# A change to a kernel

A Trainium2 kernel in raw Bass. Each change is traced through the code before it is run; then its result is given, and at the end why.

## The inputs

From the reference program:

~~~python
D_MODEL = 1024
BATCH = 1
SEQ = 512
DEPTH = 1
NSA_HEADS = 16
NSA_KV_GROUPS = 2
NSA_HEADS_PER_GROUP = NSA_HEADS // NSA_KV_GROUPS
NSA_HEAD_DIM = 64
CMP_BLOCK = 32
CMP_STRIDE = 16
CMP_HIDDEN = 256
SLC_BLOCK = 64
SLC_TOPN = 16
WINDOW = 512
Q_BLOCK = 128
ROPE_THETA = 500000.0
ROPE_DIM = NSA_HEAD_DIM // 4
FORCED_SCORE = 1.0e4
RET_HEADS = 8
RET_KEY_DIM = 64
RET_VAL_DIM = 128
RET_CHUNK = 128
RET_ROPE_THETA = 10000.0
D_FF = 2816
EPS = 1e-6
GN_EPS = 1e-5
NEG_INF = -1e30
NSA_Q_W = NSA_HEADS * NSA_HEAD_DIM
NSA_KV_W = NSA_KV_GROUPS * NSA_HEAD_DIM
NSA_GATE_W = 3 * NSA_HEADS
RET_QK_W = RET_HEADS * RET_KEY_DIM
RET_V_W = RET_HEADS * RET_VAL_DIM
IN_WIDTHS = (NSA_Q_W, NSA_KV_W, NSA_KV_W, NSA_KV_W, NSA_KV_W, NSA_KV_W, NSA_KV_W,
             NSA_GATE_W, RET_QK_W, RET_QK_W, RET_V_W, RET_V_W, 2 * D_MODEL)
D_IN = sum(IN_WIDTHS)
CHUNK = 64
D_MIX = D_MODEL
DIFF_HEADS = 4
DIFF_QK_DIM = 64
DIFF_V_DIM = 2 * DIFF_QK_DIM
DIFF_WIDTH = DIFF_HEADS * DIFF_V_DIM
def setup_inputs(seed=0):
    out = dict(first_inputs(seed))
    for name, value in second_inputs(seed + 1).items():
        if name != "x":
            out[name + "_2"] = value
    return out
def setup_inputs(seed=0):
    import zlib
    import numpy as np
    out = dict(_drawn_inputs(seed))
    spreads = {}
    factors = {'ffn1_norm': 5.458,
     'mix_norm': 4.074,
     'cmp_pos_emb': 3.727,
     'ret_gn_gain': 8.0,
     'ffn2_norm': 7.522,
     'final_norm': 2.933,
     'rel_bias_2': 3.162,
     'ada_b_2': 4.879,
     'norm_g_2': 3.673,
     'diff_q_norm_2': 8.0,
     'diff_k_norm_2': 8.0,
     'diff_lambda_2': 5.944,
     'diff_sub_norm_2': 4.576,
     'mla_q_a_norm_2': 8.0,
     'mla_kv_a_norm_2': 8.0,
     'w_uq_2': 3.551,
     'w_uk_2': 3.914,
     'mla_q_norm_2': 8.0,
     'mla_k_norm_2': 8.0}
    for name, (base, spread) in spreads.items():
        noise = np.random.default_rng([zlib.crc32(name.encode()), seed]).standard_normal(out[name].shape)
        drawn = base * np.exp(spread * noise) if base else spread * noise
        out[name] = __import__('jax').numpy.asarray(drawn.astype(out[name].dtype))
    for name, factor in factors.items():
        out[name] = (out[name] * factor).astype(out[name].dtype)
    return out
~~~

## The kernel

This version passes the check below. Parts that the changes do not touch are left out, as marked.

~~~python
from contextlib import ExitStack
import math
import numpy as np
import concourse.bass as bass
from concourse import mybir
F32 = mybir.dt.float32
F32R = mybir.dt.float32r
BF16 = mybir.dt.bfloat16
I32 = mybir.dt.int32
ALU = mybir.AluOpType
ACT = mybir.ActivationFunctionType
AX = mybir.AxisListType.X
P = 128
S = 512
D = 1024
KD = D // P
NT = S // P
# ... lines 18 to 23 left out
HEADS = 16
GROUPS = 2
DH = 64
NCMP = (S - 32) // 16 + 1
NCP = 32
NROW = 2 * NCP
RH = 8
SCALE = DH ** -0.5
# ... lines 32 to 52 left out
G_C, G_ADAB, G_MOD, G_EPS, G_GNEPS, G_MISC, G_RST = 64, 72, 96, 124, 125, 126, 132
# ... lines 54 to 56 left out
def constants():
# ... lines 58 to 85 left out
    for rep in range(4):
        for i, b in enumerate(STEP_BUCKET):
# ... lines 88 to 95 left out
    decay = np.where(d[None] >= 0, np.exp(np.maximum(d, 0)[None] * lg[:, None, None]), 0.0) * SCALE
    return c, decay.astype(np.float32)
def build(nc, A, out):
    ctx = ExitStack()
    with ctx:
        ctx.enter_context(nc.allow_non_contiguous_dma(reason="short vectors of one number a feature"))
        names = {}
        def sem(name):
            if name not in names:
                names[name] = ctx.enter_context(nc.semaphore(name))
            return names[name]
        base = [16512]
        def at(name, shape, dt, offset=None):
            size = int(np.prod(shape[1:])) * 4
            if offset is None:
                offset = base[0]
                base[0] += (size + 31) // 32 * 32
            assert offset + size <= 229344, (name, offset + size)
# ... lines 114 to 120 stand in the diff
        xg = at("xg", [P, KD, S], F32, base[0] - KD * S * 4)
        w_raw = [at(f"w_raw{i}", [P, 2048], F32) for i in range(2)]
        w_hi = [at(f"w_hi{i}", [P, 2048], F32R) for i in range(2)]
        w_lo = [at(f"w_lo{i}", [P, 2048], F32R) for i in range(2)]
# ... lines 125 to 142 left out
        swapped = [at(f"swapped{i}", [P, S], F32, ARENA + kb * KB) for i, kb in enumerate((94, 27, 90, 32))]
# ... lines 144 to 153 left out
        qT = at("qT", [P, KD, S], F32, N0)
        kv_c = at("kv_c", [P, 2, S], F32, N0 + 16 * KB)
        kv_s = at("kv_s", [P, 2, S], F32, N0 + 20 * KB)
        kz = at("kz", [P, 2, GROUPS, S], F32, N0 + 24 * KB)
        mask = at("mask", [P, S], F32, N0 + 32 * KB)
        vtok = at("vtok", [P, NT, 256], F32, N0 + 40 * KB)
        gates = at("gates", [P, NT, 48], F32, N0 + 44 * KB)
        T3 = at("T3", [P, 2, 16, NROW], F32, ARENA)
        w1 = at("w1", [P, 16, 256], F32, ARENA + 8 * KB + 256)
        w1v = [at(f"w1v{i}", [P, n, 256], F32, o) for i, (n, o) in enumerate(((8, ARENA + 84 * KB), (4, ARENA + 80 * KB), (4, N0 + 34 * KB)))]
# ... lines 164 to 177 left out
        Pm = [at(f"Pm{i}", [P, 2, S], F32, ARENA + (80 + 4 * i) * KB) for i in range(2)]
        PTm = [at(f"PTm{i}", [P, 2, S], F32, ARENA + (88 + 4 * i) * KB) for i in range(2)]
# ... lines 180 to 234 left out
        bias = at("bias", [P, NT, S], F32, ARENA + 40 * KB)
# ... lines 236 to 249 left out
        bank = [ctx.enter_context(nc.psum_tensor(f"bank{i}", [P, S], F32)) for i in range(8)]
# ... lines 251 to 317 left out
        q_hi = [part(f"q_hi{h}", kb) for h, kb in enumerate((24, 40, WH, WL))]
        k_hi = [part(f"k_hi{h}", kb) for h, kb in enumerate((26, 42, WH + 2, WL + 2))]
        q_rope = [part(f"q_rope{h}", kb) for h, kb in enumerate((28, 44, WH + 4, WL + 4))]
        kp_hi = [part(f"kp_hi{h}", kb) for h, kb in enumerate((30, 56, WH + 6, WL + 6))]
        KP_AT = (48, 50, 58, 94)
        kp = [part(f"kp{h}", kb, F32) for h, kb in enumerate(KP_AT)]
        kp_lo = [part(f"kp_lo{h}", kb) for h, kb in enumerate(KP_AT)]
# ... lines 325 to 327 left out
        for i, name in enumerate(names_in_order):
# ... lines 329 to 333 left out
        for s, (parts, kt, w) in enumerate(slabs):
# ... lines 335 to 358 left out
        pair_units = lambda hp, ts: [(hp, t, br) for t in ts for br in range(2)]
        second = pair_units(1, (3, 2, 1, 0))
        UNITS = pair_units(0, range(NT))
        UNITS += second[:2]
        for t in range(NT):
# ... lines 364 to 371 stand in the diff
        FULL_AT = {COMPRESSED: 0}
        for hp in range(1, 8):
            FULL_AT[max(u for u in range(U0) if UNITS[u][0] == hp)] = hp
        swap_buf = lambda r: swapped[r % 2 if r < 10 else r % 2 * 2 if r < 18 else 0 if r < 20 else 3]
        swap_of = lambda j: j if j < 10 else j - 1
        swap_used = {**{r: r - 1 for r in range(2, 10)}, **{r: r for r in range(12, 19)}, 19: 20}
        attended = lambda u: u + 1 - sum(1 for w in UNITS[:u + 1] if w[0] is None)
        @block.sync
        def _(sp):
            def load(dst, src, name):
                sp.dma_start(dst, src).then_inc(sem(name), 16)
# ... lines 383 to 388 left out
            for i in range(10):
                src = qT[:, i, :] if i < 8 else kv_s[:, i - 8, :]
# ... lines 391 to 396 left out
            def swap_halves(src, half, evacuated):
                r = count.get("swaps", 0)
                count["swaps"] = r + 1
                sp.wait_ge(acc_free, evacuated)
                if r in swap_used:
                    sp.wait_ge(sem("rope_done"), swap_used[r])
                for b in (0, 64):
                    for o in (0, half):
                        sp.dma_start(swap_buf(r)[b + o:b + o + half, :], src[b + half - o:b + 2 * half - o, :]).then_inc(sem(f"swap_landed{r % 2}"), 16)
            load(cst[:, 0:2 * P], A["consts"][:, 0:2 * P], "ident_landed")
            load_x(0)
            for s, (parts, kt, w) in enumerate(slabs):
# ... lines 409 to 419 left out
                if s >= 2:
                    sp.wait_ge(s_hi, s - 1)
                    sp.wait_ge(s_lo, s - 1)
                v = slab_view(w_raw[s % 2], s)
                for k0, k1, c0, c1, src in parts:
# ... lines 425 to 427 left out
                    sp.dma_start(dst, src).then_inc(s_raw[s % 2], 16)
                for tile in early.get(s - 3, []):
                    swap_halves(*tile)
                if 3 <= s < 19:
                    i = s - 3
                    if i >= 3:
                        sp.wait_ge(sem("ada_used"), i - 2)
                    load(ada_w[i % 3][:, :], wa[:, i // 2, 1536 * (i % 2):1536 * (i % 2) + 1536], f"ada_landed{i % 3}")
                if s == first_slab["qk"] + 1:
                    sp.wait_ge(acc_full, first_acc["qk"])
                    load(pos_tok[:, :], A["cmp_pos_emb"][0].rearrange("(c j) d -> c (j d)", j=2), "pos_tok_landed")
                    load(w1[:, :, :], A["cmp_k_w1"][0].rearrange("(c p) n -> p c n", p=P), "cmp_landed")
                    for i, n2 in enumerate(("cmp_k_w2", "cmp_v_w2")):
                        for dup in range(2):
                            load(w2[:, i, :, 64 * dup:64 * dup + 64], A[n2][0].rearrange("(c p) n -> p c n", p=P), "cmp_landed")
                if s == first_slab["qk"] + 3:
                    sp.wait_ge(sem("rs_ready"), 2)
# ... lines 445 to 448 left out
                        c0 += n
                if s == first_slab["zg"] + 1:
                    for i in range(2):
                        sp.wait_ge(sem(f"bias_stored{i}"), 128)
# ... lines 453 to 459 stand in the diff
                if s == first_slab["ffn1_up1"] + 3:
                    sp.wait_ge(sem("ada_used"), 16)
                    for i in range(2):
                        load(gate_b[32 * i:32 * i + 1, :], A["ada_b_2"][0:1, 2 * D + S * i:2 * D + S * i + S], "gate_b_landed")
                if s == first_slab["ffn1_down1"] + 4:
                    sp.wait_ge(sem("mod_rows_ready"), 3)
                    for j in range(6):
                        q = 32 * (j % 4)
                        load(mod_dram[j * S:(j + 1) * S].rearrange("(o n) -> o n", o=1), mod_rows[j // 4][q:q + 1, :], "mod_stored")
                if s == first_slab["ffn1_down1"] + 6:
# ... lines 470 to 476 stand in the diff
                        if pair < 2:
                            sp.wait_ge(sem("o_free"), 8)
                        else:
                            sp.wait_ge(sem("r_m"), 8 * (pair - 1))
                        for h in (2 * pair, 2 * pair + 1):
                            load(dec[h % 4], A["decay"][h], f"dec_landed{h % 4}")
                if s == first_slab["ffn2_up0"] + 2:
                    sp.wait_ge(acc_full, first_acc["ffn2_up0"])
# ... lines 485 to 487 left out
            for i in range(2 * NT):
                cols, t = slice(i // NT * 512, i // NT * 512 + 512), i % NT
                sp.wait_ge(sem("osb_ready"), i + 1)
                sp.dma_start(out[0, t * P:(t + 1) * P, cols], osb[:, t, cols]).then_inc(sem("out_stored"), 16)
            sp.wait_ge(sem("out_stored"), 32 * NT)
        @block.gpsimd
# ... lines 494 to 503 stand in the diff
            pool.wait_ge(sem("hidden_ready"), 1)
            for i in range(16):
                t = i % 4
                pool.wait_ge(sem(f"bias_landed{t}"), 16 * (i // 4 + 1))
                pool.tensor_add(bias[:, t, :], bias[:, t, :], hidden[t]).then_inc(sem("bias_ready"), 1)
        count = {}
        def tick(ins, name):
            ins.then_inc(sem(name), 1)
            count[name] = count.get(name, 0) + 1
            return count[name]
        UNITS2 = [(kind, h, t) for kind in (1, 0) for h in range(4) for t in range(NT)]
# ... lines 515 to 523 left out
        def _(act):
# ... lines 525 to 545 left out
            def square(n, k):
# ... lines 547 to 549 left out
                if n == 3:
                    if k > 1:
                        act.wait_ge(sem("sqg_added"), max(1, k - 2))
                    act.activation(sqg[k % 2][:, :], x[:, k, :], ACT.Square, scale=col[:, G_ROOT + k:G_ROOT + k + 1]).then_inc(sem("nsqg"), 1)
                act.activation((sq_w if n == 2 else sq)[k % 2][:, :], x[:, k, :], ACT.Square).then_inc(sem("nsq"), 1)
                if n == 3:
                    act.activation(xg[:, k, :], x[:, k, :], ACT.Copy, scale=col[:, G_OUT + k:G_OUT + k + 1]).then_inc(sem("xg_ready"), 1)
            def high(n, k):
                act.wait_ge(acc_free, first_acc[("xT", "ffn1_down1", "wout")[n]] + k + 1)
                g = (G_F1, G_MIX, G_F2)[n] + k
                act.activation(h_hi[:, k, :], x[:, k, :], ACT.Copy, scale=col[:, g:g + 1]).then_inc(sem("h_hi_ready"), 1)
# ... lines 561 to 570 left out
            def deviation(n):
# ... lines 572 to 574 left out
                act.activation((std, std, std_w, rsf)[n][:, :], bank[5][:, :], ACT.Sqrt, bias=col[:, G_EPS:G_EPS + 1], scale=1.0 / D).then_inc(sem("nstd"), 1)
            def big_norm(n):
# ... lines 577 to 581 left out
                else:
                    act.wait_ge(sem("gmm"), 1)
                    act.activation(std[:, :], bank[4][:, :], ACT.Sqrt, bias=col[:, G_EPS2:G_EPS2 + 1], scale=1.0 / D).then_inc(sem("token_std"), 1)
# ... lines 585 to 591 left out
            def norm_square(src):
# ... lines 593 to 595 left out
                tick(act.activation(nsq[q % 4][:, :], src, ACT.Square), "ssq")
            def norm_sqrt(sums, batch, parts, scale):
# ... lines 598 to 600 left out
                ins = act.activation(std[parts, :], bank[5][parts, :], ACT.Sqrt, bias=col[parts, G_EPS:G_EPS + 1], scale=scale)
                tick(ins, "sstd")
# ... lines 603 to 610 left out
            for k in range(4, KD):
                act.wait_ge(sem("x_full"), k - 3)
                act.activation(h_hi[:, k, :], bank[k][:, :], ACT.Copy, scale=col[:, G_F1 + k:G_F1 + k + 1]).then_inc(sem("h_hi_ready"), 1)
# ... lines 614 to 616 left out
            for t in range(NT):
                act.activation(xsq[:, :], xin[:, t, :], ACT.Square, accum_out=xstat[:, 0, t:t + 1]).then_inc(sem("x_sums"), 1)
                act.wait_ge(sem("x_sums"), t + 1)
            act.activation(xstat[:, 1, :], xstat[:, 0, :], ACT.Sqrt, bias=col[:, G_EPS:G_EPS + 1], scale=1.0 / D).then_inc(sem("nstd"), 1)
            act.wait_ge(sem("cols_ready"), 2)
            act.activation(sc_f[:, :], col[:, G_C:G_C + KD], ACT.Silu).then_inc(sem("c_silu"), 1)
            def ffn(f, n):
                def gate(i, a):
                    if f == "ffn2" and a < first_acc["ffn2_down0"]:
                        prepare(i)
                    if i % 2 == 0:
                        m = count.get("act_gate", 0)
                        act.wait_ge(acc_free, a + 1)
                        tick(act.activation(silu[m % 2][:, :], silu[m % 2][:, :], ACT.Silu), "act_gate")
# ... lines 631 to 644 left out
            def signs(i):
# ... lines 646 to 648 left out
                act.activation(step_of(i)[:, :], posb, ACT.Sign, bias=tsig[:, b:b + 1]).then_inc(sem("sign_ready"), 1)
            def prepare(i):
                if i == 7:
                    act.wait_ge(sem("lam_sum"), 1)
                    act.activation(lamt[:, 2:4], bank[7][:, 0:2], ACT.Exp).then_inc(sem("lam_exp"), 1)
# ... lines 654 to 663 left out
            def vg(i, a):
                act.wait_ge(sem("rst_ready"), 1)
                act.wait_ge(acc_full, a + 1)
                act.activation(gates[:, i, :], bank[a % 4][:, 256:304], ACT.Sigmoid, scale=col[:, G_RST + i:G_RST + i + 1]).then_inc(sem("gates_ready"), 1)
            each_slab("vg", vg, 2)
            def exps(u, b, n, maps, scale):
                act.wait_ge(sem("nm_ready"), attended(u))
                if u >= 2:
                    act.wait_ge(sem("pt_full"), u - 1)
# ... lines 673 to 681 stand in the diff
                if u >= 2:
                    act.wait_ge(sem("pv_done"), attended(u - 2))
                for i in range(maps):
                    last = act.activation(PTm[u % 2][:, i, 0:n], bank[4 + i][:, 0:n], ACT.Copy)
                last.then_inc(sem("pt_evac"), 1)
# ... lines 687 to 693 stand in the diff
                act.activation(seen, seen, ACT.Exp, scale=SCALE).then_inc(sem("p_exp"), 1)
# ... lines 695 to 701 stand in the diff
            exps1(0)
            for u in range(U0):
                if u + 1 < U0:
                    exps1(u + 1)
                evac1(u)
                if u == 2:
                    act.wait_ge(sem("gelu_in"), 1)
                    act.activation(gl[1][:, :], gl[0][:, :], ACT.Tanh, scale=0.7978845608028654).then_inc(sem("gelu_tanh"), 1)
# ... lines 710 to 716 left out
            def value_rows(i, a):
# ... lines 718 to 722 left out
                for e in range(2):
                    ins = act.activation(rv[:, t, s * 256 + e * P:s * 256 + e * P + P], bank[a % 4][:, e * P:e * P + P], ACT.Copy,
                                         scale=col[:, G_RST + t:G_RST + t + 1], accum_out=rsum[:, t, e:e + 1])
# ... lines 726 to 729 left out
            def rg(i, a):
# ... lines 731 to 735 left out
                if i == 1:
                    act.wait_ge(sem("r_sums"), 1)
                    act.activation(rstd[:, :], bank[4][:, :], ACT.Sqrt, bias=col[:, G_GNEPS:G_GNEPS + 1], scale=1.0 / P).then_inc(sem("r_std"), 1)
# ... lines 739 to 751 left out
            def bias_out(t):
# ... lines 753 to 755 left out
                act.activation(bout[t % 2][:, :], bank[6 + t % 2][:, :], ACT.Copy, scale=1.0 / SCALE).then_inc(sem("bias_out"), 1)
# ... lines 757 to 820 left out
                act.activation(q_rope[h][own, :], qm[own, 4 + h // 2, :], ACT.Copy).then_inc(sem("head_hi"), 1)
                act.activation(kp_hi[h], kp[h], ACT.Copy).then_inc(sem("head_hi"), 1)
            def diff_values(i, a):
                if i == 0:
# ... lines 825 to 831 stand in the diff
                act.activation(dv[:, t, s * 256:(s + 1) * 256], bank[a % 4][:, 0:256], ACT.Copy, scale=col[:, G_RST + t:G_RST + t + 1]).then_inc(acc_free, 1)
                if i == 4:
                    for b in range(2):
                        act.wait_ge(sem(f"bias_stored{b}"), 128)
# ... lines 836 to 838 left out
            each_slab("cq", latent, 2, 1)
            each_slab("dqa", latent_squares, 2)
            each_slab("uq", key_squares, 6)
            each_slab("dkb", query_squares, 2)
# ... lines 843 to 849 stand in the diff
                p1 = Pm[u % 2][:, 1, :]
                act.wait_ge(sem("sum_ready"), attended(u))
                act.activation(p1, p1, ACT.Copy, scale=mstat[:, u % 2, 7:8]).then_inc(sem("map1_ready"), 1)
            for v in range(len(UNITS2)):
# ... lines 854 to 860 stand in the diff
                    high_parts(2 + v // 2)
                if v >= 5 and v % 4 == 1:
                    head_out(v // 4 - 1)
            head_out(7)
# ... lines 865 to 879 left out
        def _(pe):
# ... lines 881 to 894 left out
            def mm3(o, l, r, first, last):
                pe.matmul(o, l[0], r[0], start=first, stop=False)
                pe.matmul(o, l[0], r[1], start=False, stop=False)
                return pe.matmul(o, l[1], r[0], start=False, stop=last)
# ... lines 899 to 910 left out
            def first_tiles(wh, wl, places, src, ready, between=None):
# ... lines 912 to 915 left out
                for k in range(KD):
# ... lines 917 to 919 left out
                    for i, (k0, cols) in enumerate(places):
# ... lines 921 to 940 left out
            def norm_sum(weights, quarter, start, stop, again=False):
# ... lines 942 to 945 left out
                if not again:
                    tick(ins, "smm")
            def widen(batch, quarter, row, n=1):
# ... lines 949 to 955 left out
                if n == 1:
                    c = 32 * (quarter % 2) + row
                    tick(pe.matmul(wide_bank(j)[:, :], pick[:, c:c + 1].to_broadcast([P, P]), rs_rows[quarter // 2][:, :], start=True, stop=True), "wide_full")
# ... lines 959 to 962 left out
                tick(ins, "wide_full")
# ... lines 964 to 1074 left out
            def compress(c, first=False, last=False):
                for i in range(2):
                    w = w1[:, c, :] if i == 0 else w1v[0][:, c, :] if c < 8 else w1v[c // 4 - 1][:, c % 4, :]
                    ins = pe.matmul(bank[7][64 * i:64 * i + NROW, 0:256], T3[:, i, c, :], w, start=first, stop=last)
# ... lines 1079 to 1093 left out
            def scores(u):
                hp, t, br = UNITS[u]
                if u >= 2:
                    pe.wait_ge(sem("p_exp"), u - 1)
                if hp is None:
                    pe.wait_ge(sem("rope_done"), 11)
                    for m in range(8):
                        ins = pe.matmul(bank[2 * (u % 2)][:, 2 * m * NCP:2 * (m + 1) * NCP], qT[:, m, t * P:(t + 1) * P],
                                        kcz[:, :, m // 4, :], start=True, stop=True)
# ... lines 1103 to 1112 stand in the diff
                if u:
                    pe.wait_ge(sem("pt_evac"), u)
                for i in range(maps):
                    if i:
                        pe.wait_ge(sem("p1_ready"), attended(u))
                    for b in range(blocks):
                        ins = pe.transpose(bank[4 + i][:, b * P:(b + 1) * P], Pm[u % 2][:, i, b * P:(b + 1) * P], ident)
                ins.then_inc(sem("pt_full"), 1)
# ... lines 1121 to 1127 stand in the diff
                for j in range(4):
                    ins = pe.transpose(bank[4][:, j * P:(j + 1) * P], sc[t % 2][:, 4 * j:4 * j + 4, :], ident)
                ins.then_inc(sem("pt_full"), 1)
            def values(u):
                hp, t, br = UNITS[u]
# ... lines 1133 to 1145 stand in the diff
                    if hp == 0:
                        pe.wait_ge(sem("pt_evac"), u + 1)
                    for t in range(NT):
                        for e in range(2):
                            h = 2 * hp + e
                            ins = pe.matmul(place(e, t), vcz[:, h % 4, hp // 4, :], pTc[:, t, h // 4, :], start=False, stop=t == NT - 1)
# ... lines 1152 to 1161 left out
            for u in range(U0):
                if u + 2 < U0:
# ... lines 1164 to 1167 left out
                if u < 2:
                    for c in (12 + 2 * u, 13 + 2 * u):
                        ins = compress(c, last=c == 15)
# ... lines 1171 to 1179 left out
            values(U0 - 1)
# ... lines 1181 to 1244 left out
            for m in range(KD):
                for i, src in enumerate(((a_hi, a_lo), (r_hi, r_lo))):
# ... lines 1247 to 1382 left out
            def values2(v):
# ... lines 1384 to 1391 left out
                ins.then_inc(sem("pv_done"), 1)
# ... lines 1393 to 1410 left out
            pe.wait_ge(sem("pt_evac"), U0 + len(UNITS2))
# ... lines 1412 to 1453 left out
        def _(dve):
            def done(ins, name="dve_seq"):
                dve.wait_ge(sem(name), tick(ins, name))
# ... lines 1457 to 1492 left out
            def add_square(n, k):
                s_, t_ = (sq_w, sqsum_w) if n == 2 else (sq, sqsum)
# ... lines 1495 to 1601 left out
            def prepare(m):
# ... lines 1603 to 1610 left out
                if m == 1:
# ... lines 1612 to 1615 left out
                    done(dve.tensor_scalar(lim, lim, 64.0, None, ALU.add))
                if m == 2:
                    a0, a1, a2, a3 = (z[:, :] for z in ang)
                    done(dve.tensor_scalar(a0, posb, cst[:, C_MISC + 1:C_MISC + 2], None, ALU.mult))
                    done(dve.tensor_scalar(a1, a0, 1.0 / (2 * math.pi), None, ALU.mult))
                    done(dve.tensor_scalar(a1, a1, 12582912.0, None, ALU.add))
                    done(dve.tensor_scalar(a1, a1, 12582912.0, None, ALU.subtract))
                    for part in TURN:
                        done(dve.scalar_tensor_tensor(a0, a1, -part, a0, ALU.mult, ALU.add))
                    done(dve.tensor_scalar(a1, a0, math.pi / 2, None, ALU.add))
                    done(dve.tensor_scalar(a2, a1, math.pi, -2 * math.pi, ALU.is_gt, ALU.mult))
# ... lines 1627 to 1630 left out
                if m == 3:
                    for q in range(4):
                        r = slice(32 * q, 32 * q + 32)
                        done(dve.tensor_scalar(thr[r, :], posb[r, q:S:4], cst[r, C_MISC:C_MISC + 1], None, ALU.add))
                if m == 4:
                    dve.wait_ge(sem("dcol_full"), 1)
                    done(dve.tensor_copy(dcol[:, :], bank[4][:, 0:4]))
                    done(dve.tensor_scalar(dsig[:, :], bank[4][:, 0:4], 0.5, None, ALU.mult))
                    for q in range(4):
                        r = slice(32 * q, 32 * q + 1)
                        done(dve.scalar_tensor_tensor(dsig[r, :], bank[4][r, 4:8], 0.5, dsig[r, :], ALU.mult, ALU.add))
                    done(dve.memset(wf[:, :], 0.0))
                    done(dve.memset(wsig[:, :], 0.0))
                    done(dve.tensor_scalar(tsig[:, :], thr[:, :], -1.0, 0.5, ALU.mult, ALU.add))
# ... lines 1645 to 1648 left out
                    for i, w in enumerate((wf, wsig)):
# ... lines 1650 to 1654 left out
                if m == 6:
                    done(dve.tensor_mul(col[:, G_ROOT:G_ROOT + KD], col[:, G_FIN:G_FIN + KD], col[:, G_FIN:G_FIN + KD]))
                    done(dve.tensor_scalar(col[:, G_ROOT:G_ROOT + KD], col[:, G_ROOT:G_ROOT + KD], EPS, None, ALU.add), "root_in")
                    done(dve.tensor_mul(col[:, G_OUT:G_OUT + KD], col[:, G_FIN:G_FIN + KD], col[:, G_MOD + 8:G_MOD + 16]), "gain_out")
                    done(dve.memset(col[:, G_EPS2:G_EPS2 + 1], EPS * EPS), "gain_out")
                if m == 5:
# ... lines 1661 to 1663 left out
                    done(dve.tensor_scalar(col[:, G_SUB:G_SUB + 1], col[:, G_SUB:G_SUB + 1], 1.0 - LAM_INIT, None, ALU.mult))
            step_at = [8]
            def steps(i):
# ... lines 1667 to 1669 left out
                tick(dve.tensor_scalar(step_of(i)[:, :], posb, thr[:, b:b + 1], None, ALU.is_ge), "step_ready")
# ... lines 1671 to 1675 left out
            def ffn(f, n):
                for half in range(2):
# ... lines 1678 to 1692 left out
                    if f == "ffn1" and half:
                        dve.wait_ge(sem("ada_full"), 1)
                        dve.wait_ge(sem("gate_b_landed"), 32)
                        tick(dve.tensor_copy(mod_rows[0][:, :], bank[7][:, :]), "mod_rows_ready")
                        for q in (0, 32):
                            tick(dve.tensor_add(mod_rows[1][q:q + 1, :], bank[6][q:q + 1, :], gate_b[q:q + 1, :]), "mod_rows_ready")
                    for m in range(KD):
                        free(dve.scalar_tensor_tensor(x[:, m, :], take()[:, :], 0.5, x[:, m, :], ALU.mult, ALU.add))
# ... lines 1701 to 1717 left out
            def rope_key(i):
                rope(kv_s[:, i, :], cosN, sinN,
                     [(kz[64 * e:64 * e + 64, i, g, :], (64 * g, 64 * g + 64)) for g in range(GROUPS) for e in range(2)])
            for j in range(12):
                scale_tile((qT[:, j, :] if j < 8 else (kv_c, kv_s)[(j - 8) // 2][:, j % 2, :]))
# ... lines 1723 to 1728 left out
                if j == 5:
                    dve.wait_ge(sem("mod_full"), 1)
                    done(dve.tensor_add(col[:, G_MOD:G_MOD + 16], bank[7][:, 32:48], col[:, G_ADAB:G_ADAB + 16]))
                    done(dve.scalar_tensor_tensor(col[:, G_MOD + 8:G_MOD + 16], col[:, G_MOD + 8:G_MOD + 16], 1.0, col[:, G_N2:G_N2 + 8], ALU.add, ALU.mult), "mod_ready")
                if 1 <= j <= 8:
                    rope(qT[:, j - 1, :], cosN, sinN, [(qT[:, j - 1, :], (0, P))])
# ... lines 1735 to 1739 left out
                if j >= 8 and j < 10:
                    i = j - 8
                    for g in range(GROUPS):
                        for odd in range(2):
                            q = slice(64 * g, 64 * g + 64)
                            tokens = kv_c[q, i, :].rearrange("p (n c two) -> p two c n", c=8, two=2)[:, odd, :, :]
                            for late in range(2):
                                blocks = T3[64 * odd:64 * odd + 64, i, 8 * late:8 * late + 8, NCP * g:NCP * g + NCMP]
                                place = posT[q, odd, 8 * late:8 * late + 8].unsqueeze(2).to_broadcast([64, 8, NCMP])
                                tick(dve.tensor_add(blocks, tokens[:, :, late:late + NCMP], place), "T3_ready")
                    if i:
                        tick(dve.memset(T3[:, :, :, NCMP:NROW:NCP], 0.0), "T3_ready")
# ... lines 1752 to 1754 left out
            for t in range(NT):
                dve.wait_ge(sem("gates_ready"), t + 1)
                scale_rows(vtok[:, t, :], t, 256)
# ... lines 1758 to 1761 left out
            done(dve.memset(mask[:, 0:S - P], 0.0))
            done(dve.tensor_copy(mask[:, S - P:S], cst[:, C_CAUS:C_CAUS + P]))
            def gelu_in():
# ... lines 1765 to 1767 left out
                done(dve.tensor_scalar(gl[0][:, :], gl[0][:, :], 0.044715, 1.0, ALU.mult, ALU.add))
                done(dve.tensor_mul(gl[0][:, :], gl[0][:, :], hid[:, :]), "gelu_in")
            def gelu_out():
                dve.wait_ge(sem("gelu_tanh"), 1)
                done(dve.scalar_tensor_tensor(hid[:, :], gl[1][:, :], 1.0, hid[:, :], ALU.add, ALU.mult), "hid_cmp_ready")
            def hidden_rows():
                dve.wait_ge(sem("hidT_full"), 1)
                for i in range(2):
                    turned = bank[7][:, 256:512].rearrange("p (c i g n) -> p c i g n", c=2, i=2, g=2)[:, :, i, :, 0:NCMP]
                    done(dve.tensor_scalar(hidT[:, :, i, :, 0:NCMP], turned, 0.5, None, ALU.mult), "dve_seq" if i else "hidT_ready")
# ... lines 1778 to 1796 left out
            def cmp_peaks(u, t):
                n = 8 * t + 8
                s_ = sc[t % 2][:, :, 0:n]
                add = cst[:, C_CADD + t * NCP:C_CADD + t * NCP + n].unsqueeze(1).to_broadcast([P, HEADS, n])
                dve.wait_ge(sem("s_full"), u + 1)
                if t >= 2:
                    dve.wait_ge(sem("pt_full"), UNITS.index((None, t - 2, None)) + 1)
                done(dve.tensor_add(s_, bank[2 * (u % 2)][:, :].rearrange("p (h n) -> p h n", h=HEADS)[:, :, 0:n], add))
                done(dve.reduce_max(sstat[:, 0, :], s_, AX))
                done(dve.tensor_sub(s_, s_, sstat[:, 0, :].unsqueeze(2).to_broadcast([P, HEADS, n])), "cmp_in")
            def cmp_weigh(u, t):
                n = 8 * t + 8
                s_ = sc[t % 2][:, :, 0:n]
                dve.wait_ge(sem("p_exp"), u + 1)
                if t == 0:
                    done(dve.tensor_mul(s_, s_, cst[:, C_CM01:C_CM01 + n].unsqueeze(1).to_broadcast([P, HEADS, n])))
                done(dve.reduce_sum(sstat[:, 1, :], s_, AX))
                if t == 0:
                    done(dve.tensor_scalar(sstat[:, 1, :], sstat[:, 1, :], 1e-20, None, ALU.max))
# ... lines 1816 to 1824 stand in the diff
                if hp is None:
                    if front is not None:
                        sums(front, 2)
                    cmp_peaks(u, t)
# ... lines 1829 to 1841 stand in the diff
            def pair_low(hp):
# ... lines 1843 to 1852 stand in the diff
            for u in range(U0):
                if UNITS[u][0] is None:
                    cmp_weigh(u, UNITS[u][1])
                else:
                    if u == U0 - 1:
# ... lines 1858 to 1876 left out
                if u + 2 < U0:
# ... lines 1878 to 1901 left out
            def centre(i):
# ... lines 1903 to 1906 left out
                tick(dve.scalar_tensor_tensor(v, rsum[:, t, :].unsqueeze(2).to_broadcast([P, 2, P]), -1.0 / P, v, ALU.mult, ALU.add), "rv_ready")
            def decays(i):
# ... lines 1909 to 1913 left out
                for e in range(2):
# ... lines 1915 to 1917 left out
                    tick(dve.tensor_mul(rS[2 * (i % 2) + e][:, 0:n], bank[4 + e][:, 0:n], dec[d][:, 0:n]), "r_m")
# ... lines 1919 to 1926 left out
            def spread_scale(half):
                dve.wait_ge(sem("r_wide"), half + 1)
                for q in range(4):
                    h = 4 * half + q
                    dve.wait_ge(sem("r_o"), h + 1)
                    done(dve.scalar_tensor_tensor(ro[:, h, :], ro[:, h, :], col[:, G_GN + h:G_GN + h + 1], bank[4 + q][:, :], ALU.mult, ALU.mult), "r_scaled")
# ... lines 1933 to 1937 left out
            for m in range(KD):
# ... lines 1939 to 1941 left out
                if m == 1:
                    dve.wait_ge(sem("r_std"), 1)
                    done(dve.reciprocal(rinv[:, :], rstd[:, :]), "r_inv")
# ... lines 1945 to 1982 left out
            def spread(what, i):
                if what == "k":
                    j = count.get("wide_used", 0)
                    dve.wait_ge(sem("wide_full"), j + 1)
                    done(dve.scalar_tensor_tensor(kp[i], ckr[:, 1, :], col[:, G_KP:G_KP + 1], wide_bank(j)[:, :], ALU.mult, ALU.mult))
# ... lines 1988 to 1992 left out
            def low_part(h, i):
# ... lines 1994 to 2003 left out
                tick(ins, "head_split")
            def evacuate(dst, t=None):
# ... lines 2006 to 2017 left out
                if slot == 3:
                    dve.wait_ge(sem("nstd"), 4)
                    done(dve.reciprocal(rsf[:, :], rsf[:, :]))
# ... lines 2021 to 2038 left out
                if slot == 27:
                    dve.wait_ge(sem("sign_ready"), 64)
                    for t in range(NT):
                        done(dve.tensor_scalar(hidden[t], posb, lim[:, t:t + 1], NEG, ALU.is_ge, ALU.mult), "hidden_ready" if t == 3 else "dve_seq")
# ... lines 2043 to 2072 left out
            def peaks2(v):
# ... lines 2074 to 2077 left out
                add = hidden[t] if kind else bias[:, t, :]
# ... lines 2079 to 2089 left out
                tick(dve.tensor_scalar(mstat[:, u % 2, 7:8], mstat[:, u % 2, 7:8], neglam, None, ALU.mult), "sum_ready")
            def weigh2(v):
# ... lines 2092 to 2096 left out
                    tick(dve.scalar_tensor_tensor(p0, p0, mstat[:, u % 2, 6:7], Pm[u % 2][:, 1, :], ALU.mult, ALU.add), "p_ready")
                    return
                sums(u, 1)
                dve.wait_ge(sem("sum_ready"), attended(u))
                tick(dve.tensor_scalar(p0, p0, mstat[:, u % 2, 6:7], None, ALU.mult), "p_ready")
# ... lines 2102 to 2163 left out
~~~

## The check

Each version is built for the chip and then run in the instruction-level simulator with its race detector on. The run must end, and the outputs must be finite and agree with the reference within bounds. A version can fail by a data race, a semaphore race, a deadlock, NaN or inf, wrong values, a read of memory that it has not written, or a refusal by the build. The simulator fills memory that was never written with NaN and refuses most reads of bytes that still belong to an earlier tile.

## Change 1, to the kernel above

~~~diff
--- before.py
+++ after.py
@@ -114,7 +114,7 @@
             return nc.alloc_sbuf_tensor_at(name, shape, dt, offset=offset)
         cst = at("cst", [P, C_END], F32)
         col = at("col", [P, G_END], F32)
-        mstat = at("mstat", [P, 2, 8], F32)
+        mstat = at("mstat", [P, 2, 16], F32)
         x = at("x", [P, KD, S], F32)
         h_hi = at("h_hi", [P, KD, S], F32R)
         h_lo = at("h_lo", [P, KD, S], F32R)
@@ -364,8 +364,12 @@
             UNITS += [second[2 + t], (None, t, None)]
         COMPRESSED = len(UNITS) - 1
         UNITS += second[6:]
+        BOTH = 2
         for hp in range(2, 8):
-            UNITS += pair_units(hp, range(NT))
+            UNITS += [(hp, t, BOTH) for t in range(2)] + pair_units(hp, range(2, NT))
+        branches = lambda br: (0, 1) if br == BOTH else (br,)
+        widths = lambda u: len(branches(UNITS[u][2])) * (UNITS[u][1] + 1) * P
+        span = lambda t, i: slice(i * (t + 1) * P, (i + 1) * (t + 1) * P)
         U0 = len(UNITS)
         score_bank = lambda u: bank[2 * (u % 2):2 * (u % 2) + 2] if u < U0 else bank[2 - 2 * (u % 2):4 - 2 * (u % 2)]
         FIRST = [min(u for u in range(U0) if UNITS[u][0] == hp) for hp in range(8)]
@@ -453,7 +457,7 @@
                     for h in range(4):
                         for t in range(NT):
                             if h:
-                                sp.wait_ge(sem("nm_ready"), 80 + 4 * h - 3 + t)
+                                sp.wait_ge(sem("nm_ready"), attended(U0 - 1) + 13 + 4 * h + t)
                             else:
                                 sp.wait_ge(sem("s_full"), U0 + 8)
                             load(bias[:, t, :], bias_dram[h, t * P:(t + 1) * P, :], f"bias_landed{t}")
@@ -470,7 +474,7 @@
                     sp.wait_ge(sem("mod_stored"), 16 * 6)
                     load(mod_turn[:, :], mod_dram[0:2 * D].rearrange("(k p) -> k p", p=P), "mod_landed")
                 if s == first_slab["zg"] + 2:
-                    sp.wait_ge(sem("nm_ready"), 84)
+                    sp.wait_ge(sem("nm_ready"), attended(U0 + 19))
                     load(gate_row[:, :], mod_dram[2 * D:3 * D].rearrange("(o n) -> o n", o=1).broadcast_to([P, D]), "gate_landed")
                 for pair, at_slab in enumerate((first_slab["rv"], first_slab["rv"], first_slab["rg"], first_slab["rg"] + 1)):
                     if s == at_slab:
@@ -494,10 +498,11 @@
         def _(pool):
             def weigh(u):
                 hp, t, br = UNITS[u]
-                n, g0 = (t + 1) * P, 6 * hp + 1 + br
                 pool.wait_ge(sem("sum_ready"), attended(u))
-                p_ = Pm[u % 2][:, 0, 0:n]
-                pool.tensor_scalar(p_, p_, mstat[:, u % 2, 6:7], gates[:, t, g0:g0 + 1], ALU.mult, ALU.mult).then_inc(sem("p_ready"), 1)
+                for i, b in enumerate(branches(br)):
+                    p_, g0 = Pm[u % 2][:, 0, span(t, i)], 6 * hp + 1 + b
+                    ins = pool.tensor_scalar(p_, p_, mstat[:, u % 2, 8 * i + 6:8 * i + 7], gates[:, t, g0:g0 + 1], ALU.mult, ALU.mult)
+                ins.then_inc(sem("p_ready"), 1)
             for u in range(U0):
                 if UNITS[u][0] is not None:
                     weigh(u)
@@ -673,9 +678,11 @@
                 else:
                     act.wait_ge(sem("w1v_used"), u + 1)
                 for i in range(maps):
-                    last = act.activation(Pm[u % 2][:, i, 0:n], score_bank(u)[i][:, 0:n], ACT.Exp,
-                                          bias=mstat[:, u % 2, 2 + i:3 + i], scale=scale,
-                                          accum_out=mstat[:, u % 2, 4 + i:5 + i])
+                    for j in range(b):
+                        c, m = slice(j * n, j * n + n), 8 * j + i
+                        last = act.activation(Pm[u % 2][:, i, c], score_bank(u)[i][:, c], ACT.Exp,
+                                              bias=mstat[:, u % 2, 2 + m:3 + m], scale=scale,
+                                              accum_out=mstat[:, u % 2, 4 + m:5 + m])
                 last.then_inc(sem("p_exp"), 1)
             def evac(u, n, maps):
                 act.wait_ge(sem("pt_full"), u + 1)
@@ -687,7 +694,7 @@
             def exps1(u):
                 hp, t, br = UNITS[u]
                 if hp is not None:
-                    exps(u, 0, (t + 1) * P, 2, -1.0)
+                    exps(u, len(branches(br)), (t + 1) * P, 2, -1.0)
                     return
                 seen = sc[t % 2][:, :, 0:8 * t + 8]
                 act.wait_ge(sem("cmp_in"), t + 1)
@@ -695,7 +702,7 @@
             def evac1(u):
                 hp, t, br = UNITS[u]
                 if hp is not None:
-                    evac(u, (t + 1) * P, 2)
+                    evac(u, widths(u), 2)
                     return
                 act.wait_ge(sem("pt_full"), u + 1)
                 act.activation(pTc[:, t, :, :].rearrange("p j q -> p (j q)"), bank[4][:, :], ACT.Copy).then_inc(sem("pt_evac"), 1)
@@ -825,7 +832,7 @@
                     norm_sqrt(22, 1, slice(0, P), col[:, G_ADAB:G_ADAB + 1])
                     act.wait_ge(sem("rst_ready"), 2)
                 if i == 7:
-                    exps(U0, 0, S, 1, -1.0)
+                    exps(U0, 1, S, 1, -1.0)
                 act.wait_ge(acc_full, a + 1)
                 act.wait_ge(acc_free, a)
                 s, t = i // 4, i % 4
@@ -843,7 +850,7 @@
             each_slab("ukv", rest_squares, 8)
             each_slab("dv", diff_values, 4)
             def head_out(i):
-                act.wait_ge(sem("pv_done"), 64 + 4 * i + 4)
+                act.wait_ge(sem("pv_done"), attended(U0 - 1) + 4 * i + 4)
                 act.activation((latent_out + diff_out)[i], bank[6 + i % 2][:, :], ACT.Copy).then_inc(sem("o_free"), 1)
             def weigh_second_map(v):
                 u = U0 + v
@@ -854,7 +861,7 @@
                 if UNITS2[v][0] == 0:
                     weigh_second_map(v)
                 if v + 1 < len(UNITS2):
-                    exps(U0 + 1 + v, 0, S, 2 - UNITS2[v + 1][0], -1.0)
+                    exps(U0 + 1 + v, 1, S, 2 - UNITS2[v + 1][0], -1.0)
                 evac(U0 + v, S, 1)
                 if v in (0, 2):
                     act.wait_ge(acc_full, first_acc["zg"])
@@ -1103,10 +1110,11 @@
                     ins.then_inc(sem("s_full"), 1)
                     return
                 n, g = (t + 1) * P, hp // 4
-                for e in range(2):
-                    r = slice(64 * e, 64 * e + 64)
-                    ins = pe.matmul(bank[2 * (u % 2) + e][:, 0:n], qT[r, hp, t * P:(t + 1) * P], kz[r, br, g, 0:n],
-                                    start=True, stop=True)
+                for i, b in enumerate(branches(br)):
+                    for e in range(2):
+                        r = slice(64 * e, 64 * e + 64)
+                        ins = pe.matmul(bank[2 * (u % 2) + e][:, span(t, i)], qT[r, hp, t * P:(t + 1) * P], kz[r, b, g, 0:n],
+                                        start=True, stop=True)
                 ins.then_inc(sem("s_full"), 1)
             def turn(u, blocks, maps):
                 pe.wait_ge(sem("p_ready"), attended(u))
@@ -1121,7 +1129,7 @@
             def turn1(u):
                 hp, t, br = UNITS[u]
                 if hp is not None:
-                    turn(u, t + 1, 2)
+                    turn(u, widths(u) // P, 2)
                     return
                 pe.wait_ge(sem("cmp_p"), t + 1)
                 pe.wait_ge(sem("pt_evac"), u)
@@ -1133,13 +1141,15 @@
                 place = lambda e, t: bank[6 + hp % 2][64 * e:64 * e + 64, t * P:(t + 1) * P]
                 if hp is not None:
                     pe.wait_ge(sem("pt_evac"), u + 1)
-                    if u >= 2 and (t, br) == (0, 0):
+                    if u >= 2 and t == 0 and br in (0, BOTH):
                         pe.wait_ge(sem("o_free"), hp - 1)
-                    c = 128 * br + 64 * (hp // 4)
-                    for b in range(t + 1):
-                        for e in range(2):
-                            ins = pe.matmul(place(e, t), vtok[:, b, c:c + 64], PTm[u % 2][:, e, b * P:(b + 1) * P],
-                                            start=u in FIRST and b == 0, stop=False)
+                    for i, branch in enumerate(branches(br)):
+                        c = 128 * branch + 64 * (hp // 4)
+                        for b in range(t + 1):
+                            k = i * (t + 1) + b
+                            for e in range(2):
+                                ins = pe.matmul(place(e, t), vtok[:, b, c:c + 64], PTm[u % 2][:, e, k * P:(k + 1) * P],
+                                                start=u in FIRST and k == 0, stop=False)
                     ins.then_inc(sem("pv_done"), 1)
                 if u in FULL_AT:
                     hp = FULL_AT[u]
@@ -1816,9 +1826,9 @@
                 done(dve.reciprocal(sstat[:, 2, :], sstat[:, 1, :]))
                 done(dve.tensor_mul(sstat[:, 2, :], sstat[:, 2, :], gates[:, t, 0:48:3]))
                 done(dve.tensor_mul(s_, s_, sstat[:, 2, :].unsqueeze(2).to_broadcast([P, HEADS, n])), "cmp_p")
-            def neg_scores(u, i, n, add, scale):
-                s_ = score_bank(u)[i][:, 0:n]
-                return dve.tensor_tensor_reduce(s_, s_, add, -scale, 3.0e38, ALU.add, ALU.min, mstat[:, u % 2, 2 + i:3 + i])
+            def neg_scores(u, i, n, add, scale, j=0):
+                s_, m = score_bank(u)[i][:, j * n:j * n + n], 8 * j + 2 + i
+                return dve.tensor_tensor_reduce(s_, s_, add, -scale, 3.0e38, ALU.add, ALU.min, mstat[:, u % 2, m:m + 1])
             def peaks(u):
                 hp, t, br = UNITS[u]
                 front = u - 1 if u and u != 4 and UNITS[u - 1][0] is not None else None
@@ -1829,13 +1839,19 @@
                     return
                 n = (t + 1) * P
                 dve.wait_ge(sem("s_full"), u + 1)
-                neg_scores(u, 0, n, mask[:, S - n:S], SCALE)
+                js = range(len(branches(br)))
+                for j in js:
+                    neg_scores(u, 0, n, mask[:, S - n:S], SCALE, j)
                 if front is not None:
                     sums(front, 2)
-                tick(neg_scores(u, 1, n, mask[:, S - n:S], SCALE), "nm_ready")
+                for j in js:
+                    ins = neg_scores(u, 1, n, mask[:, S - n:S], SCALE, j)
+                tick(ins, "nm_ready")
             def sums(u, maps):
                 dve.wait_ge(sem("p_exp"), u + 1)
-                tick(dve.reciprocal(mstat[:, u % 2, 6:6 + maps], mstat[:, u % 2, 4:4 + maps]), "sum_ready")
+                both = 2 if u < U0 and UNITS[u][2] == BOTH else 1
+                stat = mstat[:, u % 2, :].rearrange("p (j c) -> p j c", j=2)[:, 0:both, :]
+                tick(dve.reciprocal(stat[:, :, 6:6 + maps], stat[:, :, 4:4 + maps]), "sum_ready")
             def pair_high(hp):
                 dve.wait_ge(sem("pair_full"), hp + 1)
                 done(dve.tensor_copy(a_hi[:, hp, :], bank[6 + hp % 2][:, :]))
@@ -1843,10 +1859,11 @@
                 done(dve.tensor_sub(a_lo[:, hp, :], bank[6 + hp % 2][:, :], a_hi[:, hp, :]), "o_free")
             def weigh_second(u):
                 hp, t, br = UNITS[u]
-                g1 = 6 * hp + 4 + br
-                p_ = Pm[u % 2][:, 1, 0:(t + 1) * P]
                 dve.wait_ge(sem("sum_ready"), attended(u))
-                tick(dve.tensor_scalar(p_, p_, mstat[:, u % 2, 7:8], gates[:, t, g1:g1 + 1], ALU.mult, ALU.mult), "p1_ready")
+                for i, b in enumerate(branches(br)):
+                    p_, g1 = Pm[u % 2][:, 1, span(t, i)], 6 * hp + 4 + b
+                    ins = dve.tensor_scalar(p_, p_, mstat[:, u % 2, 8 * i + 7:8 * i + 8], gates[:, t, g1:g1 + 1], ALU.mult, ALU.mult)
+                tick(ins, "p1_ready")
             dve.wait_ge(sem("gates_ready"), 4)
             peaks(0)
             peaks(1)
~~~

### Trace

1. The diff by hunk.
   - `mstat` goes from [P,2,8] to [P,2,16].
   - `UNITS` merges both branches for t=0 and t=1 of pairs 2..7, with helpers `branches`, `widths` and `span`.
   - The SP waits on `nm_ready` are rewritten through `attended`.
   - Pool `weigh` loops over branches and increments `p_ready` on the last.
   - ACT `exps` uses `b` as a branch count; `evac1` uses `widths(u)`; the calls from U0 on pass 1; `head_out` uses `attended(U0 - 1)`.
   - PE scores write `span(t, i)` of banks 0-3; `turn1` takes `widths(u) // P` blocks; `values` loops over branches into bank 6 or 7.
   - DVE `neg_scores`, `peaks`, `sums` and `weigh_second` gain a branch index.

2. Unit counts. The first part is 8 + 2 + 8 + 2 = 20 units, four of them `None`; `COMPRESSED` is 17 in both versions. The old tail is 6×8 = 48, so U0 = 68. The new tail is 6×(2+4) = 36, so U0 = 56. Both are even, so `u % 2` for the second phase keeps its parity and `score_bank` still switches halves. `attended(U0-1)` was 64 and is now 52.

3. Do the rewritten constants agree? The old `80 + 4 * h - 3 + t` is 77+4h+t, and 64+13+4h+t is the same number. The old 84 equals `attended(68+19)` = 88-4; now 76-4 = 72, which is 52 plus the same 20 second-phase units. The old `64 + 4 * i + 4` becomes 52+4i+4. All three keep their meaning, since `nm_ready` and `pv_done` tick once per attended unit.

4. Widths and banks. For t=0, `span` gives 0:128 and 128:256, width 256. For t=1 it gives 0:256 and 256:512, width 512 fp32 = 2 KiB, exactly one bank and exactly the row of `Pm`, `PTm` and banks 4 and 5. Single-branch t=3 also gives 512. Nothing overruns.

5. Score matmuls. Four are issued per merged unit, each `start=True, stop=True`. Does the second `start=True` damage the first branch? The Trainium skill's PSUM page says that `first_mm` clears bits over the bank, not data, and neither result accumulates later, so the first columns keep their values. Could two row tiles meet in one bank? Rows 0-63 always go to bank `2 * (u % 2)` and rows 64-127 to the next bank, so the e index keeps them apart. `kz[r, 1, ...]` was already read by pair 0's branch 1 units.

6. Bank reuse. Scores(22) waits `p_exp` ≥ 21, the exp of unit 20. The single increment sits on the last of four ACT instructions, and that queue is strict FIFO. The old code already put it on the last of two.

7. `mstat` columns. With m = 8j+i, the minima go to 2,3 and 10,11; the sums to 4,5 and 12,13. `sums` views 16 columns as j=2 by c=8 and writes 6,7 and 14,15. Pool reads `8 * i + 6`; DVE reads `8 * i + 7`. Every column is written before it is read. For unmerged units `both` is 1, so unwritten 12,13 are not read. For u ≥ U0 the `u < U0` test stops an index past `UNITS`.

8. Are these columns overwritten early? `neg_scores(22)` follows `s_full` ≥ 23, behind `p_exp` 21, so the exp of 20 has finished with its bias. `accum_out` for 22 follows `nm_ready`, ticked after `sums(20)` on DVE. `sums(22)` follows `p_exp` 23, and that exp waited for `pt_full` ≥ 21, meaning `turn(20)`, which itself waited for `p_ready` and `p1_ready`. Both weighers of unit 20 have then read 6,7,14,15. This closes for the new half as well as the old.

9. `peaks` order, middle trip u=30. For merged units both maps' j loops run, with `sums(29)` between, then one tick on the last. The earlier reductions carry no increment, but the passing code also had `neg_scores(u, 0, ...)` complete ahead of the ticked one on that strict FIFO queue. The added operand is one PSUM tensor plus the SBUF `mask`, within the one-PSUM-input rule. The same mask slice served both branches before.

10. Pool `weigh`. Two instructions cover disjoint columns of `Pm` and only the last increments `p_ready`. Could the first still be writing? The GPSIMD page says that each core starts the next instruction after its share of the former, and completion needs every core with writes drained. Both use the same partition split, so the last completion covers both. Neither reads the other's output. Operands are SBUF only. The count remains one per attended unit.

11. Turn and evacuation. Merged t=1 takes four blocks, t=0 two. Map 1's `Pm` columns are scaled by two DVE instructions with one `p1_ready`, waited before the e=1 transposes. `evac` copies 256 or 512 columns, exactly those transposed.

12. `values`. First trip of pair 2 is u=20, t=0: k=0 has `start=True` for e=0 and e=1, on different quadrant pairs of the bank, and k=1 adds branch 1. Then t=1: k = 0..3 map to b = 0,1,0,1 with c = 0 or 128 plus the group offset, `start` false. Bits in those columns are clear, so the first write overwrites and the rest add. Last trip, pair 7 (7,3,1) is u=55 and is in `FULL_AT`. The lambda `place` sees the same hp.

13. Does the `o_free` wait survive? `br in (0, BOTH)` at t=0 catches the merged unit, so pair 2 waits for 1 and pair 7 for 6. `pair_low` supplies them; where DVE calls `pair_high` and `pair_low` is left out, so that placement is not checkable.

14. `exps` callers. `exps1` passes 1 or 2, and U0 and `U0 + 1 + v` pass 1, so the inner loop always binds `last`. The printed body has no other use of `b`. Gate columns `6 * hp + 1 + b` and `6 * hp + 4 + b` equal the old ones.

15. Space. `mstat` grows from 64 to 128 bytes per partition, moving later buffers by 64, still a multiple of 32. `C_END` and the top are left out, so no total can be formed; the growth is small.

16. No fault follows from the printed lines. The riskiest new access is the second branch's statistics at 12-15 together with the half-bank scores; `stat = ...[:, 0:both, :]` and the `pt_full` wait in `exps` close it. The remaining risk is in unseen lines tied to the unit list and the 64 bytes. The forecast is that the version passes.

Verdict before the run: it passes the check (chance of passing: 82 in 100).

### Result

The version passed the check. It also gave the right result on a Trainium2 chip.

## Why change 1 passed

A near version deadlocked:

~~~text
DeadlockException: Deadlock detected!
simulate(): machine quiescent with 40 timeline(s) still parked — deadlock:
  core 0 I-1135: parked on SemWait { wait: SyncWait { sync_type: semaphore, id: 136, ant_name: Some("bias_landed0"), wait_mode: sem_ge_imm, wait_value: Some(32), wait_reg: None }, receive_overhead_ns: 35 }
  core 0 I-11513: parked on SemWait { wait: SyncWait { sync_type: semaphore, id: 163, ant_name: Some("p_exp"), wait_mode: sem_ge_imm, wait_value: Some(64), wait_reg: None }, receive_overhead_ns: 29 }
[cut]
~~~

From that version to this one:

~~~diff
--- before.py
+++ after.py
@@ -458,5 +458,5 @@
                         for t in range(NT):
                             if h:
-                                sp.wait_ge(sem("nm_ready"), 80 + 4 * h - 3 + t)
+                                sp.wait_ge(sem("nm_ready"), attended(U0 - 1) + 13 + 4 * h + t)
                             else:
                                 sp.wait_ge(sem("s_full"), U0 + 8)
@@ -475,5 +475,5 @@
                     load(mod_turn[:, :], mod_dram[0:2 * D].rearrange("(k p) -> k p", p=P), "mod_landed")
                 if s == first_slab["zg"] + 2:
-                    sp.wait_ge(sem("nm_ready"), 84)
+                    sp.wait_ge(sem("nm_ready"), attended(U0 + 19))
                     load(gate_row[:, :], mod_dram[2 * D:3 * D].rearrange("(o n) -> o n", o=1).broadcast_to([P, D]), "gate_landed")
                 for pair, at_slab in enumerate((first_slab["rv"], first_slab["rv"], first_slab["rg"], first_slab["rg"] + 1)):
@@ -851,5 +851,5 @@
             each_slab("dv", diff_values, 4)
             def head_out(i):
-                act.wait_ge(sem("pv_done"), 64 + 4 * i + 4)
+                act.wait_ge(sem("pv_done"), attended(U0 - 1) + 4 * i + 4)
                 act.activation((latent_out + diff_out)[i], bank[6 + i % 2][:, :], ACT.Copy).then_inc(sem("o_free"), 1)
             def weigh_second_map(v):
~~~

The easiest place to break was the waits that counted old units. Merging two branches at t = 0 and 1 of pairs 2 to 7 cuts `U0` from 68 to 56 and the attended units before it from 64 to 52, so every constant built on 64 is 12 too high.

The near version differs only in three such waits. Its ACT queue reaches `head_out(0)` in iteration v = 5 and waits for `pv_done` ≥ 64 + 4 = 68. With 52 as base, that needs second-phase unit 15. By then ACT has issued the exps of units up to 62, so `p_exp` stands at 63, and the message shows I-11513 parked on `p_exp` ≥ 64. That increment belongs to unit 63 and sits behind `head_out(0)`: a cycle, likely the first one met.

The other line, `bias_landed0` ≥ 32, is Pool waiting for head 1's bias. Its load waits for `nm_ready` ≥ 81, now unit v = 28, while head 1 is first needed at v = 20; this would also block if ACT went on (not run).

`attended(U0 - 1) + 4 * i + 4` gives 56, and `attended(U0 - 1) + 13 + 4 * h + t` gives 69, unit v = 16 as before. `attended(U0 + 19)` gives 72. The rule, that a wait must be reachable before what depends on it, comes from the code and the message.

The trace in hindsight. The forecast was right. Step 3 decided it: 81 to 69, 84 to 72 and 68 to 56 all name the same second-phase units as before, as recounted.

Step 9 is false in its trip: "middle trip u=30. For merged units both maps' j loops run" picks unit 30, which is (3, 3, 0) with one branch; the merged units of pair 3 are 26 and 27. Its argument holds for those.

Step 3's `nm_ready` count rests partly on `peaks2`, which is partly left out. Steps 13 and 15 left the `pair_low` placement and the space total open; the pass settles both for this version. Step 16 named the statistics as riskiest, but the near run points to step 3's waits.

To carry over. When merging loop units shortens a list, recompute every semaphore wait whose constant embeds the old unit count, on every engine, and check which unit each new value names.
